# A change to a kernel

A Trainium2 kernel in Tile. Each change is traced through the code before it is run; then its result is given, and at the end why.

## The inputs

From the reference program:

~~~python
D_MODEL = 1024
BATCH = 1
SEQ = 512
DEPTH = 4
CHUNK = 64
N_MIXERS = 3
N_GLA = (DEPTH + 2) // 3
N_MLA = (DEPTH + 1) // 3
N_CONV = DEPTH // 3
ALPHA = (2 * DEPTH) ** 0.25
BETA = (8 * DEPTH) ** -0.25
LN_EPS = 1e-5
RMS_EPS = 1e-6
PLE_DIM = 256
D_FF = 4 * D_MODEL
MAX_OFFSET = 4096
GLA_HEADS = 4
GLA_DK = D_MODEL // 2 // GLA_HEADS
GLA_DV = D_MODEL // GLA_HEADS
GLA_GATE_RANK = 16
GLA_TAU = 16.0
GLA_HK = GLA_HEADS * GLA_DK
GLA_HV = GLA_HEADS * GLA_DV
GLA_SPLITS = [GLA_HK, 2 * GLA_HK, 2 * GLA_HK + GLA_HV, 2 * GLA_HK + GLA_HV + D_MODEL]
GLA_IN = 2 * GLA_HK + GLA_HV + D_MODEL + GLA_GATE_RANK
MLA_HEADS = 8
MLA_NOPE = 128
MLA_ROPE = 64
MLA_V = 128
MLA_Q_RANK = 256
MLA_KV_RANK = 256
MLA_IN = MLA_Q_RANK + MLA_KV_RANK + MLA_ROPE
ROPE_BASE = 10000.0
Q_BLOCK = 128
CONV_WIDTH = 3
kernel_name = 'hybrid_gla_mla_shortconv_deepnorm_trunk'
~~~

The reference program's inputs, by name, type and shape:

~~~text
x: float32 [1, 512, 1024]
p: float32 [4, 1, 512, 256]
positions: int32 [1, 512]
gla_w_in: float32 [2, 1024, 3088]
gla_w_gate_up: float32 [2, 16, 512]
gla_b_gate: float32 [2, 512]
gla_norm_g: float32 [2, 256]
gla_w_out: float32 [2, 1024, 1024]
mla_w_in: float32 [1, 1024, 576]
mla_q_norm: float32 [1, 256]
mla_kv_norm: float32 [1, 256]
mla_w_uq: float32 [1, 256, 1536]
mla_w_ukv: float32 [1, 256, 2048]
mla_w_out: float32 [1, 1024, 1024]
conv_w_in: float32 [1, 1024, 3072]
conv_w: float32 [1, 3, 1024]
conv_w_out: float32 [1, 1024, 1024]
ln_g: float32 [4, 2, 1024]
ln_b: float32 [4, 2, 1024]
mlp_w1: float32 [4, 1024, 4096]
mlp_w2: float32 [4, 4096, 1024]
ple_w_gate: float32 [4, 1024, 1024]
ple_w_proj: float32 [4, 256, 1024]
~~~

## The kernel

This version passes the check below.

~~~python
import math
from contextlib import ExitStack
import numpy as np
import concourse.bass as bass
import concourse.tile as tile
from concourse import mybir
from concourse._compat import with_exitstack
F32 = mybir.dt.float32
F32R = mybir.dt.float32r
I32 = mybir.dt.int32
AF = mybir.ActivationFunctionType
ALU = mybir.AluOpType
AX = mybir.AxisListType
ENG = mybir.EngineType
P = 128
T = 512
NT = T // P
D = 1024
KB = D // P
DEPTH = 4
ALPHA = (2 * DEPTH) ** 0.25
LN_EPS = 1e-5
RMS_EPS = 1e-6
GH = 4
TAU = 16.0
AHEAD = 1
LEVELS = (64, 32, 16, 8, 4, 2, 1)
MH = 8
NEG = -1.0e30
MAGIC = 12582912.0
PIECE = 512
def _pieces(x, bits, n):
    out = []
    for _ in range(n - 1):
        s = 2.0 ** (bits - 1 - math.floor(math.log2(abs(x))))
        c = math.floor(x * s) / s
        out.append(c)
        x -= c
    out.append(float(np.float32(x)))
    return out
@with_exitstack
def trunk(ctx: ExitStack, tc: tile.TileContext, I: dict, out: bass.AP, layers=range(DEPTH)):
    nc = tc.nc
    V, A, G, PE, SP = nc.vector, nc.scalar, nc.gpsimd, nc.tensor, nc.sync
    wraw = ctx.enter_context(tc.tile_pool(name="wraw", bufs=2))
    wspl = ctx.enter_context(tc.tile_pool(name="wspl", bufs=4))
    r8 = ctx.enter_context(tc.tile_pool(name="r8", bufs=10))
    xnp = ctx.enter_context(tc.tile_pool(name="xnp", bufs=4))
    t2 = ctx.enter_context(tc.tile_pool(name="t2", bufs=8))
    gbp = ctx.enter_context(tc.tile_pool(name="gbp", bufs=1))
    cp = ctx.enter_context(tc.tile_pool(name="cp", bufs=1))
    sm = ctx.enter_context(tc.tile_pool(name="sm", bufs=2))
    pp = ctx.enter_context(tc.tile_pool(name="pp", bufs=8, space=bass.MemoryType.PSUM))
    dp = ctx.enter_context(tc.tile_pool(name="dp", bufs=2, space=bass.MemoryType.DRAM))
    ctx.enter_context(tc.manual_schedule(engines={ENG.PE}))
    cnt = [0]
    def nm(s):
        cnt[0] += 1
        return f"{s}_{cnt[0]}"
    def ring(shape, dt=F32):
        return r8.tile(shape, dt, tag="r8", name=nm("r"))
    def tmp(dt=F32, shape=(P, T)):
        return t2.tile(list(shape), dt, tag="t2", name=nm("t"))
    def bank():
        return pp.tile([P, T], F32, tag="ps", name=nm("ps"))
    def small(n, tag, bufs=2):
        return sm.tile([P, n], F32, tag=tag, name=nm(tag), bufs=bufs)
    def f(ap):
        return ap.bitcast(F32)
    def split(h, l, src, pre=None):
        A.copy(h, src)
        return V.tensor_tensor(out=l, in0=src, in1=f(h), op=ALU.subtract)
    def wload(ap, n=2048):
        raw = wraw.tile([P, 2048], F32, tag="raw", name=nm("raw"))
        h = wspl.tile([P, 2048], F32R, tag="wh", name=nm("wh"))
        l = wspl.tile([P, 2048], F32R, tag="wl", name=nm("wl"))
        SP.dma_start(raw[:, :n], ap)
        for c in range(0, n, PIECE):
            split(h[:, c : c + PIECE], l[:, c : c + PIECE], raw[:, c : c + PIECE])
        return h, l
    def v3(pair, c):
        return tuple(t.rearrange("p (k c) -> p k c", c=c) for t in pair)
    def mm3(o, a, b, start, stop):
        (ah, al), (bh, bl) = a, b
        PE.matmul(o, ah, bh, start=start, stop=False)
        PE.matmul(o, ah, bl, start=False, stop=False)
        PE.matmul(o, al, bh, start=False, stop=stop)
    ident = cp.tile([P, P], F32, tag="ident", name="ident")
    masks = cp.tile([P, len(LEVELS) + 1, P], I32, tag="masks", name="masks")
    ones = cp.tile([P, P], F32R, tag="ones", name="ones")
    nhalf = cp.tile([P, 4], F32, tag="nhalf", name="nhalf")
    bgate = cp.tile([P, 2, 4], F32, tag="bgate", name="bgate")
    normg = cp.tile([P, 2, 2], F32, tag="normg", name="normg")
    convw = cp.tile([P, 3, KB], F32, tag="convw", name="convw")
    freq = cp.tile([P, 2], F32, tag="freq", name="freq")
    perm = cp.tile([P, P], F32R, tag="perm", name="perm")
    def load_constants():
        V.memset(nhalf, -0.5)
        V.memset(f(ones), 1.0)
        praw = tmp()[:, :P]
        for t, n in ((bgate, "gla_bg"), (ident, "c_ident"), (masks, "c_masks"), (normg, "gla_ng"), (convw, "conv_w"),
                     (freq, "c_freq"), (praw, "c_perm")):
            SP.dma_start(t, I[n])
        A.copy(perm, praw)
    pend = []
    def flush(n=None):
        k = len(pend) if n is None else min(n, len(pend))
        for _ in range(k):
            pend.pop(0)()
    def rstd_of(dst, src, n, scale, eps):
        V.tensor_scalar(out=dst, in0=src, scalar1=scale, scalar2=eps, op0=ALU.mult, op1=ALU.add)
        G.tensor_tensor(out=dst, in0=dst, in1=nhalf[:, :n], op=ALU.pow)
    def ln_half(z, st, hf):
        V.bn_stats(st[:, 6 * hf : 6 * hf + 6], z[:, hf * 512 : hf * 512 + 512])
    def ln_apply(z, st, gb):
        mv = small(2, "mv")
        V.bn_aggr(mv, st.rearrange("p (a b) -> p a b", b=6))
        rs = small(1, "rs")
        rstd_of(rs, mv[:, 1:2], 1, 1.0, LN_EPS)
        V.scalar_tensor_tensor(out=z, in0=z, scalar=mv[:, 0:1], in1=gb[:, 0, :], op0=ALU.subtract, op1=ALU.mult)
        V.scalar_tensor_tensor(out=z, in0=z, scalar=rs, in1=gb[:, 1, :], op0=ALU.mult, op1=ALU.add)
    def ln_tr(t, z, xh, xl):
        for c in range(2):
            ps = bank().rearrange("p (k q) -> p k q", q=P)
            for k in range(4):
                PE.transpose(ps[:, k, :], z[:, (c * 4 + k) * P : (c * 4 + k + 1) * P], ident)
            sl = slice(t * P, t * P + P)
            split(xh[c][:, :, sl], xl[c][:, :, sl], ps)
    def new_xT():
        xh = [ring([P, 4, T], F32R) for _ in range(2)]
        xl = [ring([P, 4, T], F32R) for _ in range(2)]
        return xh, xl
    def load_gb(i, j):
        gb = gbp.tile([P, 2, D], F32, tag="gb", name=nm("gb"))
        SP.dma_start(gb[:, 0, :], I["ln_g"][2 * i + j : 2 * i + j + 1, :].broadcast_to([P, D]))
        SP.dma_start(gb[:, 1, :], I["ln_b"][2 * i + j : 2 * i + j + 1, :].broadcast_to([P, D]))
        return gb
    def xk(x, k, sl=slice(None)):
        xh, xl = x
        return xh[k // 4][:, k % 4, sl], xl[k // 4][:, k % 4, sl]
    def stat_group(w, cb, x, nk=KB, sl=slice(None), o=None, hooks={}):
        ps = bank() if o is None else o
        for k in range(nk):
            if k in hooks:
                hooks[k]()
            c = slice(cb * P, cb * P + P)
            mm3(ps[:, sl], (w[0][:, k, c], w[1][:, k, c]), xk(x, k, sl), k == 0, k == nk - 1)
        return ps
    def nat_group(lhs, ws, t, hooks={}):
        ps = bank()
        n = len(ws) * 4
        for k in range(n):
            if k in hooks:
                hooks[k]()
            w = ws[k // 4]
            mm3(ps, lhs(k, t), (w[0][:, k % 4, :], w[1][:, k % 4, :]), k == 0, k == n - 1)
        return ps
    def add_norm(lhs, unit, xn, gb, scaled, pre=None):
        sts = [small(12, f"st{t}", 1) for t in range(NT)]
        new = []
        for hf in range(2):
            ws = [v3(wload(unit(hf, c)), 512) for c in range(2)]
            for t in range(NT):
                hk = pre(t) if hf == 0 and pre else {}
                if hf == 1 and t >= 2:
                    new = new or [new_xT()]
                    hk = {5: lambda t=t: ln_tr(t - 2, xn[t - 2], *new[0])}
                ps = nat_group(lhs, ws, t, hk)
                z = xn[t][:, hf * 512 : hf * 512 + 512]
                if scaled:
                    V.scalar_tensor_tensor(out=z, in0=z, scalar=ALPHA, in1=ps, op0=ALU.mult, op1=ALU.add)
                else:
                    V.tensor_tensor(out=z, in0=z, in1=ps, op=ALU.add)
                ln_half(xn[t], sts[t], hf)
                if hf == 1:
                    ln_apply(xn[t], sts[t], gb)
        return new[0]
    def out_proj(i, lhs, wname, j, xn, pre=None):
        return add_norm(lhs, lambda hf, c: I[wname][j, hf, c], xn, load_gb(i, 0), True, pre)
    def mlp(i, x, xn):
        def hidden_out(ps, hh, hl, fb):
            r = tmp()
            A.activation(r, ps, AF.Relu)
            A.activation(r, r, AF.Square)
            split(hh[:, fb, :], hl[:, fb, :], r)
        hid = {}
        def up(g):
            ws = [v3(wload(I["mlp_w1"][i, 2 * g + u]), 256) for u in range(2)]
            hh, hl = ring([P, 4, T], F32R), ring([P, 4, T], F32R)
            hid[g] = (hh, hl)
            if g > 0:
                for fb in range(4):
                    hidden_out(stat_group(ws[fb // 2], fb % 2, x), hh, hl, fb)
                return
            pss = [bank() for _ in range(4)]
            for half in range(2):
                for fb in range(4):
                    hk = {}
                    if half == 0 and fb in (1, 3):
                        hk = {2: lambda t=2 + fb // 2: ln_tr(t, xn[t], *x)}
                    stat_group(ws[fb // 2], fb % 2, x, sl=slice(half * 256, half * 256 + 256), o=pss[fb], hooks=hk)
                    if half == 1:
                        hidden_out(pss[fb], hh, hl, fb)
        def lhs_of(g):
            hs = [hid.pop(2 * g), hid.pop(2 * g + 1)]
            def lhs(k, t):
                s = slice(t * P, t * P + P)
                return tuple(h[:, k % 4, s] for h in hs[k // 4])
            return lhs
        def down(g):
            lhs = lhs_of(g)
            for hf in range(2):
                ws = [v3(wload(I["mlp_w2"][i, hf, 2 * g + c]), 512) for c in range(2)]
                for t in range(NT):
                    ps = nat_group(lhs, ws, t)
                    z = xn[t][:, hf * 512 : hf * 512 + 512]
                    if g == 0:
                        V.scalar_tensor_tensor(out=z, in0=z, scalar=ALPHA, in1=ps, op0=ALU.mult, op1=ALU.add)
                    else:
                        V.tensor_tensor(out=z, in0=z, in1=ps, op=ALU.add)
        up(0)
        up(1)
        for g in range(3):
            up(2 * g + 2)
            down(g)
            up(2 * g + 3)
        return add_norm(lhs_of(3), lambda hf, c: I["mlp_w2"][i, hf, 6 + c], xn, load_gb(i, 1), False)
    def ple(i, x, xn, last):
        pT = v3(wload(I["pT"][i], 1024), 512)
        wp = v3(wload(I["ple_proj"][i]), 1024)
        proj = [ring([P, 4, T]) for _ in range(2)]
        for db in range(KB):
            ps = bank()
            for k in range(2):
                c = slice(db * P, db * P + P)
                mm3(ps, (wp[0][:, k, c], wp[1][:, k, c]), (pT[0][:, k, :], pT[1][:, k, :]), k == 0, k == 1)
            A.copy(proj[db // 4][:, db % 4, :], ps)
            if db == 1:
                ln_tr(2, xn[2], *x)
            if db == 5:
                ln_tr(3, xn[3], *x)
        if not last:
            nh, nl = new_xT()
            xd = dp.tile([T, D], F32, tag="xd", name=nm("xd"))
        else:
            nh = nl = xd = None
        ins = None
        for db in range(KB):
            if db % 2 == 0:
                wg = v3(wload(I["ple_gate"][i, db // 2]), 256)
            xh, xl = xk(x, db)
            xs = tmp()
            V.tensor_tensor(out=xs, in0=f(xh), in1=f(xl), op=ALU.add)
            sg = tmp()
            if last and db == KB - 1:
                ps = bank()
                for q in range(2):
                    sl = slice(256 * q, 256 * q + 256)
                    stat_group(wg, db % 2, x, sl=sl, o=ps)
                for q in range(2):
                    sl = slice(256 * q, 256 * q + 256)
                    A.activation(sg[:, sl], ps[:, sl], AF.Sigmoid)
                    V.tensor_tensor(out=sg[:, sl], in0=sg[:, sl], in1=proj[db // 4][:, db % 4, sl], op=ALU.mult)
                    V.tensor_tensor(out=sg[:, sl], in0=sg[:, sl], in1=xs[:, sl], op=ALU.add)
                    SP.dma_start(out[db * P : db * P + P, sl], sg[:, sl])
                continue
            ps = stat_group(wg, db % 2, x)
            A.activation(sg, ps, AF.Sigmoid)
            V.tensor_tensor(out=sg, in0=sg, in1=proj[db // 4][:, db % 4, :], op=ALU.mult)
            V.tensor_tensor(out=sg, in0=sg, in1=xs, op=ALU.add)
            if last:
                SP.dma_start(out[db * P : db * P + P, :], sg)
                continue
            ins = split(nh[db // 4][:, db % 4, :], nl[db // 4][:, db % 4, :], sg)
            def back(sg=sg, db=db):
                ps = bank().rearrange("p (t q) -> p t q", q=P)
                for t in range(NT):
                    PE.transpose(ps[:, t, :], sg[:, t * P : t * P + P], ident)
                o = tmp()
                o3 = o.rearrange("p (t q) -> p t q", q=P)
                A.copy(o3, ps)
                SP.dma_start(xd.rearrange("(t p) d -> p t d", p=P)[:, :, db * P : db * P + P], o3)
            pend.append(back)
            if len(pend) > 2:
                flush(1)
        return (nh, nl), xd, ins
    def load_xn(xd, after):
        xn = []
        with tc.issue_after(after.ins):
            for t in range(NT):
                z = xnp.tile([P, D], F32, tag="xn", name=nm("xn"))
                A.dma_start(z, xd[t * P : t * P + P, :])
                xn.append(z)
        return xn
    def gla(i, j, x, xd, first=None):
        em, exps = [], []
        k4, q4, T4 = ring([P, GH, T]), ring([P, GH, T]), ring([P, GH, T])
        def load(name, u):
            return v3(wload(I[name][j, u]), 256)
        w = load("gla_k", 0) if first is None else v3(first[:2], 256)
        pss = [bank(), bank()]
        for k in range(KB):
            for h in range(2):
                c = slice(h * P, h * P + P)
                mm3(pss[h], (w[0][:, k, c], w[1][:, k, c]), xk(x, k), k == 0, k == KB - 1)
        for h in range(2):
            A.copy(k4[:, h, :], pss[h])
        if first is None:
            graw = wraw.tile([P, 2048], F32, tag="raw", name=nm("raw"))
            SP.dma_start(graw[:, :1536], I["gla_g"][j])
        else:
            graw = first[2]
        gs = wspl.tile([P, 2048], F32R, tag="wh", name=nm("wh"))
        ul = wspl.tile([P, 2048], F32R, tag="wl", name=nm("wl"))
        r32, s32 = (w[:, :1024].rearrange("p (n c) -> p n c", c=32) for w in (graw, gs))
        A.copy(s32[:, :, 0:16], r32[:, :, 0:16])
        V.tensor_tensor(out=s32[:, :, 16:32], in0=r32[:, :, 16:32], in1=f(s32[:, :, 0:16]), op=ALU.subtract)
        uc = slice(1024, 1536)
        split(gs[:, uc], ul[:, uc], graw[:, uc])
        ps = bank()
        g8 = gs[:, :1024].rearrange("p (k c) -> p k c", c=P)
        for k in range(KB):
            xh, xl = xk(x, k)
            PE.matmul(ps, g8[:, k, :], xh, start=k == 0, stop=False)
            PE.matmul(ps, g8[:, k, :], xl, start=False, stop=k == KB - 1)
        gh, gl = tmp(F32R), tmp(F32R)
        split(gh, gl, ps)
        flush()
        def gate_logs():
            for hh in range(GH):
                z = bank()
                c = slice(1024 + hh * P, 1024 + hh * P + P)
                mm3(z, (gs[:, c], ul[:, c]), (gh, gl), True, True)
                b = bgate[:, j, hh : hh + 1]
                e = tmp()
                A.activation(e, z, AF.Abs, bias=b)
                m = tmp()
                V.tensor_scalar(out=m, in0=z, scalar1=b, scalar2=0.0, op0=ALU.add, op1=ALU.min)
                last = A.activation(e, e, AF.Exp, scale=-1.0)
                em.append((e, m))
            with tc.issue_after(last.ins):
                for hh, (e, m) in enumerate(em):
                    last = A.activation(e, e, AF.Ln, bias=1.0)
                    V.tensor_tensor(out=m, in0=m, in1=e, op=ALU.subtract)
                    for t in range(NT):
                        s = slice(t * P, t * P + P)
                        V.tensor_tensor_scan(T4[:, hh, s], f(ones), m[:, s], 0.0, ALU.mult, ALU.add)
            exps.append(last)
        w = load("gla_k", 1)
        if first is not None:
            load_constants()
        for cb in range(2):
            A.copy(k4[:, 2 + cb, :], stat_group(w, cb, x))
            if cb == 0:
                gate_logs()
        Pd = ring([P, GH, NT, P])
        St = [ring([P, 2, 3, 256]) for _ in range(2)]
        def act_exp(o, a):
            with tc.issue_after(exps[0].ins):
                exps.append(A.activation(o, a, AF.Exp, scale=1.0 / TAU))
        def tt(ap, t):
            return ap[:, t * P : t * P + P]
        def bank3():
            return bank().rearrange("p (t q) -> p t q", q=P)
        def single(h, mi, factors):
            e = []
            def prep():
                hl = tmp(F32R), tmp(F32R)
                split(*hl, factors())
                e.extend(hl)
            def mm():
                ps = bank()
                for n, m in enumerate(e):
                    PE.matmul(ps, ones, m, start=n == 0, stop=n == 1)
                keep(h, mi, ps.rearrange("p (t q) -> p t q", q=P))
            return prep, mm
        def keep(h, mi, ps):
            V.copy_predicated(Pd[:, h], masks[:, mi, :].unsqueeze(1).broadcast_to([P, NT, P]), ps)
        def own(h):
            def factors():
                y = tmp()
                V.tensor_tensor(out=y, in0=q4[:, h, :], in1=k4[:, h, :], op=ALU.mult)
                return y
            return single(h, len(LEVELS), factors)
        def neighbour(h):
            def factors():
                e = tmp()[:, : T // 2]
                y = tmp()
                t2v, k2v, y2v = (a.rearrange("p (n c) -> p n c", c=2) for a in (T4[:, h, :], k4[:, h, :], y))
                G.tensor_tensor(out=e, in0=t2v[:, :, 1], in1=t2v[:, :, 0], op=ALU.subtract)
                act_exp(e, e)
                for c in range(2):
                    V.tensor_tensor(out=y2v[:, :, c], in0=k2v[:, :, 1 - c], in1=e, op=ALU.mult)
                V.tensor_tensor(out=y, in0=y, in1=q4[:, h, :], op=ALU.mult)
                return y
            return single(h, len(LEVELS) - 1, factors)
        def level(h, li):
            e = []
            def prep():
                b = LEVELS[li]
                nb = T // (2 * b)
                d = tmp()
                tv = T4[:, h, :].rearrange("p (n c b) -> p n c b", c=2, b=b)
                dv = d.rearrange("p (n c b) -> p n c b", c=2, b=b)
                ref = tv[:, :, 0, b - 1 : b].broadcast_to([P, nb, b])
                G.tensor_tensor(out=dv[:, :, 0, :], in0=ref, in1=tv[:, :, 0, :], op=ALU.subtract)
                G.tensor_tensor(out=dv[:, :, 1, :], in0=tv[:, :, 1, :], in1=ref, op=ALU.subtract)
                act_exp(d, d)
                kE = tmp()
                V.tensor_tensor(out=kE, in0=k4[:, h, :], in1=d, op=ALU.mult)
                qE = tmp()
                (G if li % 2 else V).tensor_tensor(out=qE, in0=q4[:, h, :], in1=d, op=ALU.mult)
                e.extend((kE, qE))
            def mm():
                ps = bank3()
                for t in range(NT):
                    PE.matmul(ps[:, t, :], tt(e[0], t), tt(e[1], t), start=True, stop=True)
                if li:
                    keep(h, li, ps)
                else:
                    A.copy(Pd[:, h], ps)
                    G.memset(Pd[64:128, h, :, 0:64], 0.0)
            return prep, mm
        def inter(h):
            e = {}
            def prep():
                e["g"] = small(3, "gend")
                t3 = T4[:, h, :].rearrange("p (t q) -> p t q", q=P)[:, 0:3, :]
                act_exp(e["g"], t3[:, :, P - 1])
                d = e["d"] = tmp()[:, : 3 * P]
                G.tensor_tensor(out=d.rearrange("p (t q) -> p t q", q=P),
                                in0=t3[:, :, P - 1 : P].broadcast_to([P, 3, P]), in1=t3, op=ALU.subtract)
                act_exp(d, d)
                V.tensor_tensor(out=d, in0=k4[:, h, : 3 * P], in1=d, op=ALU.mult)
            def turn():
                ps = bank()
                for t in range(3):
                    PE.transpose(tt(ps, t), tt(e["d"], t), ident)
                kI = e["k"] = tmp()[:, : 3 * P]
                A.copy(kI, ps[:, : 3 * P])
            def mm():
                st = St[h // 2][:, h % 2]
                for n in range(2):
                    ps = bank()
                    os = [(t, ps[:, t % 2 * 256 : t % 2 * 256 + 256]) for t in range(2 * n, min(2 * n + 2, 3))]
                    for t, o in os:
                        PE.matmul(o, tt(e["k"], t), v[t][:, h * 256 : h * 256 + 256], start=True, stop=True)
                    for t, o in os:
                        if t == 0:
                            A.copy(st[:, 0, :], o)
                        else:
                            V.scalar_tensor_tensor(out=st[:, t, :], in0=st[:, t - 1, :], scalar=e["g"][:, t : t + 1],
                                                   in1=o, op0=ALU.mult, op1=ALU.add)
            return [(prep, turn), (lambda: None, mm)]
        def q_in(h):
            def prep():
                eT = tmp()
                act_exp(eT, T4[:, h, :])
                V.tensor_tensor(out=q4[:, h, :], in0=q4[:, h, :], in1=eT, op=ALU.mult)
            return (lambda: None), prep
        items = []
        for h in range(GH):
            mine = [level(h, li) for li in range(len(LEVELS) - 1)] + [neighbour(h), own(h)]
            more = [(inter(h - 1), (2, 5))] if 0 < h < 3 else [(inter(2), (1, 3)), (inter(3), (4, 6))] if h == 3 else []
            for n, m in enumerate(mine):
                items.append(m)
                items += [it[at.index(n)] for it, at in more if n in at]
            items.append(q_in(h))
        prepped, done, groups = [0], [0], [0]
        def step(last=False):
            groups[0] += 1
            while done[0] < len(items) and (last or done[0] * 17 < groups[0] * len(items)):
                while prepped[0] < min(done[0] + 1 + AHEAD, len(items)):
                    items[prepped[0]][0]()
                    prepped[0] += 1
                items[done[0]][1]()
                done[0] += 1
        for u in range(2):
            w = load("gla_q", u)
            for cb in range(2):
                h = 2 * u + cb
                A.mul(q4[:, h, :], stat_group(w, cb, x), 128.0 ** -0.5)
                if h >= 2:
                    step()
        v = [xnp.tile([P, D], F32, tag="xn", name=nm("v")) for _ in range(NT)]
        for hf in range(2):
            ws = [v3(wload(I["gla_v"][j, hf, c]), 512) for c in range(2)]
            for t in range(NT):
                ps = nat_group(lambda k, t: xk(x, k, slice(t * P, t * P + P)), ws, t)
                vi = A.copy(v[t][:, hf * 512 : hf * 512 + 512], ps)
                step()
        r = [ring([P, 4, T]) for _ in range(2)]
        for u in range(4):
            w = load("gla_r", u)
            for cb in range(2):
                b = 2 * u + cb
                A.copy(r[b // 4][:, b % 4, :], stat_group(w, cb, x))
                step()
        step(True)
        for b in range(KB):
            rb = r[b // 4][:, b % 4, :]
            with tc.issue_after(exps[-1].ins):
                A.activation(rb, rb, AF.Silu)
            V.tensor_scalar(out=rb, in0=rb, scalar1=normg[:, j, b % 2 : b % 2 + 1], scalar2=None, op0=ALU.mult)
        if xd is None:
            xd = I["x"]
        xn = load_xn(xd, vi)
        oT = [None] * NT
        osc = {}
        def pv(t):
            ss = small(4, "ss")
            pss = []
            osc[t] = [tmp(), tmp()]
            for hp in range(2):
                ps = bank()
                pss.append(ps)
                for hh in range(2):
                    h = 2 * hp + hh
                    o = ps[:, hh * 256 : hh * 256 + 256]
                    if t:
                        PE.matmul(o, q4[:, h, t * P : t * P + P], St[hp][:, hh, t - 1, :], start=True, stop=False)
                    PE.matmul(o, Pd[:, h, t, :], v[t][:, h * 256 : h * 256 + 256], start=t == 0, stop=True)
                for hh in range(2):
                    h = 2 * hp + hh
                    o = ps[:, hh * 256 : hh * 256 + 256]
                    c = slice(hh * 256, hh * 256 + 256)
                    A.activation(osc[t][hp][:, c], o, AF.Square, accum_out=ss[:, h : h + 1])
            rs = small(4, "rs4")
            rstd_of(rs, ss, 4, 1.0 / 256, RMS_EPS)
            for hp in range(2):
                o = osc[t][hp]
                for hh in range(2):
                    h = 2 * hp + hh
                    c = slice(hh * 256, hh * 256 + 256)
                    V.tensor_scalar(out=o[:, c], in0=pss[hp][:, c], scalar1=rs[:, h : h + 1], scalar2=None, op0=ALU.mult)
        def gate(t):
            oT[t] = ring([P, 2, KB, P], F32R)
            for c in range(2):
                ps = bank().rearrange("p (k q) -> p k q", q=P)
                for k in range(4):
                    PE.transpose(ps[:, k, :], osc[t][c][:, k * P : k * P + P], ident)
                y = tmp()
                y3 = y.rearrange("p (k q) -> p k q", q=P)
                V.tensor_tensor(out=y3, in0=ps, in1=r[c][:, :, t * P : t * P + P], op=ALU.mult)
                split(oT[t][:, 0, c * 4 : c * 4 + 4, :], oT[t][:, 1, c * 4 : c * 4 + 4, :], y3)
        def pre(t):
            if t == 0:
                pv(0)
                pv(1)
                pv(2)
                gate(0)
                pv(3)
                gate(1)
                return {4: lambda: gate(2)}
            return {4: lambda: gate(3)} if t == 1 else {}
        return out_proj(i, lambda k, t: (oT[t][:, 0, k, :], oT[t][:, 1, k, :]), "gla_out", j, xn, pre), xn
    def mla(i, x, xd, dep):
        gq = gbp.tile([P, 2, D], F32, tag="gb", name=nm("gq"))
        gain = gq[:, 0, 0:512]
        SP.dma_start(gq[:, 0, 0:512], I["mla_gain"][0:1, :].broadcast_to([P, 512]))
        posi = gq[:, 0, 512:1024].bitcast(I32)
        SP.dma_start(posi, I["pos"].broadcast_to([P, T]))
        misc = ring([P, 2, T])
        COS, SIN = misc[:, 0, :], misc[:, 1, :]
        ws = [v3(wload(I["mla_c"][c]), 512) for c in range(2)]
        cn = []
        cT = (ring([P, 4, T], F32R), ring([P, 4, T], F32R))
        def c_tr(t):
            ps = bank().rearrange("p (k q) -> p k q", q=P)
            for k in range(4):
                PE.transpose(ps[:, k, :], cn[t][:, k * P : k * P + P], ident)
            sl = slice(t * P, t * P + P)
            split(cT[0][:, :, sl], cT[1][:, :, sl], ps)
        for t in range(NT):
            hk = {6: lambda t=t: c_tr(t - 1)} if t else {5: flush}
            ps = nat_group(lambda k, t: xk(x, k, slice(t * P, t * P + P)), ws, t, hk)
            ss = small(2, "ss2")
            o = tmp()
            for c in range(2):
                cc = slice(c * 256, c * 256 + 256)
                sq = A.activation(o[:, cc], ps[:, cc], AF.Square, accum_out=ss[:, c : c + 1])
            rs = small(2, "rs2")
            rstd_of(rs, ss, 2, 1.0 / 256, RMS_EPS)
            for c in range(2):
                cc = slice(c * 256, c * 256 + 256)
                V.scalar_tensor_tensor(out=o[:, cc], in0=ps[:, cc], scalar=rs[:, c : c + 1], in1=gain[:, cc],
                                       op0=ALU.mult, op1=ALU.mult)
            cn.append(o)
        wk = v3(wload(I["mla_kr"], 1024), 128)
        ps_kr = stat_group(wk, 0, x, hooks={6: lambda: c_tr(3)})
        with tc.issue_after(dep.ins):
            V.tensor_copy(SIN, posi)
            V.tensor_scalar(out=SIN, in0=SIN, scalar1=freq[:, 0:1], scalar2=None, op0=ALU.mult)
            V.tensor_scalar(out=COS, in0=SIN, scalar1=1.0 / (2 * math.pi), scalar2=MAGIC, op0=ALU.mult, op1=ALU.add)
            V.tensor_scalar(out=COS, in0=COS, scalar1=MAGIC, scalar2=None, op0=ALU.subtract)
            for c in _pieces(2 * math.pi, 8, 4):
                V.scalar_tensor_tensor(out=SIN, in0=COS, scalar=-c, in1=SIN, op0=ALU.mult, op1=ALU.add)
            tp = float(np.float32(2 * math.pi))
            pi = float(np.nextafter(np.float32(math.pi), np.float32(0)))
            V.tensor_scalar(out=COS, in0=SIN, scalar1=pi, scalar2=-tp, op0=ALU.is_gt, op1=ALU.mult)
            V.tensor_tensor(out=SIN, in0=SIN, in1=COS, op=ALU.add)
            V.tensor_scalar(out=COS, in0=SIN, scalar1=-pi, scalar2=tp, op0=ALU.is_lt, op1=ALU.mult)
            V.tensor_tensor(out=SIN, in0=SIN, in1=COS, op=ALU.add)
            V.tensor_scalar(out=SIN, in0=SIN, scalar1=pi, scalar2=-pi, op0=ALU.min, op1=ALU.max)
            V.scalar_tensor_tensor(out=COS, in0=SIN, scalar=-1.0, in1=SIN, op0=ALU.mult, op1=ALU.max)
            V.tensor_scalar(out=COS, in0=COS, scalar1=-1.0, scalar2=math.pi / 2, op0=ALU.mult, op1=ALU.add)
            with tc.issue_after(sq.ins):
                A.activation(COS, COS, AF.Sin)
                A.activation(SIN, SIN, AF.Sin)
            V.tensor_scalar(out=SIN, in0=SIN, scalar1=freq[:, 1:2], scalar2=None, op0=ALU.mult)
        def rope(dst, ps, scale):
            h, l, y = tmp(F32R), tmp(F32R), tmp()
            A.mul(h, ps, scale)
            V.scalar_tensor_tensor(out=l, in0=ps, scalar=scale, in1=f(h), op0=ALU.mult, op1=ALU.subtract)
            V.scalar_tensor_tensor(out=y, in0=ps, scalar=scale, in1=COS, op0=ALU.mult, op1=ALU.mult)
            def fin():
                sw = bank()
                PE.matmul(sw, perm, h, start=True, stop=False)
                PE.matmul(sw, perm, l, start=False, stop=True)
                z = tmp()
                V.tensor_tensor(out=z, in0=sw, in1=SIN, op=ALU.mult)
                V.tensor_tensor(out=y, in0=y, in1=z, op=ALU.add)
                for rows, dh, dl in dst:
                    split(dh[rows], dl[rows], y[rows])
            pend.append(fin)
        kr = ring([P, 4, T], F32R)
        V.memset(f(kr[64:128, 0:2, :]), 0.0)
        V.memset(f(kr[0:64, 2:4, :]), 0.0)
        rope([(slice(64 * e, 64 * e + 64), kr[:, 2 * e, :], kr[:, 2 * e + 1, :]) for e in range(2)], ps_kr, 1.0)
        def lat_group(w, cb, b0):
            ps = bank()
            for k in range(2):
                c = slice(cb * P, cb * P + P)
                mm3(ps, (w[0][:, k, c], w[1][:, k, c]), (cT[0][:, b0 + k, :], cT[1][:, b0 + k, :]), k == 0, k == 1)
            return ps
        wv = v3(wload(I["mla_uv"]), 1024)
        v = [xnp.tile([P, D], F32, tag="xn", name=nm("v")) for _ in range(NT)]
        def values(t):
            for hf in range(2):
                ps = bank()
                for k in range(2):
                    c = slice(hf * 512, hf * 512 + 512)
                    s = slice(t * P, t * P + P)
                    mm3(ps, (cT[0][:, 2 + k, s], cT[1][:, 2 + k, s]), (wv[0][:, k, c], wv[1][:, k, c]), k == 0, k == 1)
                dst = v[t][:, hf * 512 : hf * 512 + 512]
                vi = A.copy(dst, ps)
            return vi
        for t in range(NT - 1):
            values(t)
            if t == 1:
                flush()
        qs = 192.0 ** -0.5
        qr = ring([P, 4, T], F32R), ring([P, 4, T], F32R)
        wr = v3(wload(I["mla_uqr"], 1024), 512)
        def q_rope(b):
            rope([(slice(0, P), qr[0][:, b, :], qr[1][:, b, :])], lat_group(wr, b, 0), qs)
        q_rope(0)
        wq = v3(wload(I["mla_uqn"]), 1024)
        wk = v3(wload(I["mla_uk"]), 1024)
        prob, probT, obank, heads = {}, {}, {}, {}
        def head(h):
            qk = heads[h] = ring([P, 4, T], F32R)
            ps = lat_group(wq, h, 0)
            A.mul(qk[:, 0, :], ps, qs)
            V.scalar_tensor_tensor(out=qk[:, 1, :], in0=ps, scalar=qs, in1=f(qk[:, 0, :]), op0=ALU.mult, op1=ALU.subtract)
            split(qk[:, 2, :], qk[:, 3, :], lat_group(wk, h, 2))
        def score(h, t):
            ps = bank()
            n = (t + 1) * P
            sl = slice(t * P, t * P + P)
            qk, e = heads[h], h % 2 * 2
            mm3(ps[:, :n], (qk[:, 0, sl], qk[:, 1, sl]), (qk[:, 2, :n], qk[:, 3, :n]), True, False)
            mm3(ps[:, :n], tuple(a[:, h // 2, sl] for a in qr), (kr[:, e, :n], kr[:, e + 1, :n]), False, True)
            V.memset(ps[0:64, n - 64 : n], NEG)
            mx = small(1, "mx", 4)
            V.tensor_reduce(out=mx, in_=ps[:, :n], axis=AX.X, op=ALU.max, negate=True)
            e = tmp()
            sme = small(1, "sme", 4)
            A.activation(e[:, :n], ps[:, :n], AF.Exp, bias=mx, accum_out=sme)
            V.reciprocal(sme, sme)
            V.tensor_scalar(out=e[:, :n], in0=e[:, :n], scalar1=sme, scalar2=None, op0=ALU.mult)
            prob[h, t] = e
        items = [(h, t) for h in range(MH) for t in range(NT)]
        head(0)
        flush()
        head(1)
        for n in range(3):
            score(*items[n])
        vi = values(NT - 1)
        head(2)
        xn = load_xn(xd, vi)
        oT = {}
        def ptr(h, t):
            e = prob.pop((h, t))
            ps = bank()
            for s in range(t + 1):
                PE.transpose(ps[:, s * P : s * P + P], e[:, s * P : s * P + P], ident)
            pt = tmp()
            n = (t + 1) * P
            if t % 2:
                A.copy(pt[:, :n], ps[:, :n])
            else:
                V.tensor_copy(pt[:, :n], ps[:, :n])
            probT[h, t] = pt
        def pvm(h, t):
            if t == 0:
                obank[h] = bank()
            o = obank[h]
            pt = probT.pop((h, t))
            for s in range(t + 1):
                PE.matmul(o[:, t * P : t * P + P], v[s][:, h * P : h * P + P], pt[:, s * P : s * P + P],
                          start=s == 0, stop=s == t)
            if t == NT - 1:
                if h % 2 == 0:
                    oT[h // 2] = ring([P, 4, T], F32R)
                split(oT[h // 2][:, h % 2, :], oT[h // 2][:, 2 + h % 2, :], obank.pop(h))
        def advance(n):
            if n < len(items):
                score(*items[n])
                if n % NT == 3 and 2 < n // NT + 2 < MH:
                    head(n // NT + 2)
                if n % 8 == 4 and n // 8 < 3:
                    q_rope(n // 8 + 1)
                if n % 8 == 6:
                    flush()
            if 0 <= n - 3 < len(items):
                ptr(*items[n - 3])
            if 0 <= n - 5 < len(items):
                pvm(*items[n - 5])
        for n in range(3, len(items) + 2):
            advance(n)
        def pre(t):
            return {n + 1: lambda n=n: advance(len(items) + 2 + n) for n in range(3)} if t == 0 else {}
        def lhs(k, t):
            s = slice(t * P, t * P + P)
            return oT[k // 2][:, k % 2, s], oT[k // 2][:, 2 + k % 2, s]
        return out_proj(i, lhs, "mla_out", 0, xn, pre), xn
    def conv(i, x, xd):
        oT = []
        xn = None
        for u in range(4):
            wc = [v3(wload(I["conv_in"][s, u]), 256) for s in range(1)]
            if u % 2 == 0:
                oT.append((ring([P, 4, T], F32R), ring([P, 4, T], F32R)))
            ct, zt = [], []
            for cb in range(2):
                ps = stat_group(wc[0], cb, x)
                c = tmp()
                ci = A.copy(c, ps)
                ct.append(c)
                flush()
            wu = v3(wload(I["conv_in"][1, u]), 256)
            for cb in range(2):
                b = 2 * u + cb
                ps = stat_group(wu, cb, x)
                y = ct[cb]
                V.tensor_tensor(out=y, in0=y, in1=ps, op=ALU.mult)
                z = tmp()
                V.tensor_scalar(out=z, in0=y, scalar1=convw[:, 2, b : b + 1], scalar2=None, op0=ALU.mult)
                for d in (1, 2):
                    V.scalar_tensor_tensor(out=z[:, d:], in0=y[:, : T - d], scalar=convw[:, 2 - d, b : b + 1],
                                           in1=z[:, d:], op0=ALU.mult, op1=ALU.add)
                zt.append(z)
            wb = v3(wload(I["conv_in"][2, u]), 256)
            for cb in range(2):
                b = 2 * u + cb
                ps = stat_group(wb, cb, x)
                z = zt[cb]
                V.tensor_tensor(out=z, in0=z, in1=ps, op=ALU.mult)
                split(oT[b // 4][0][:, b % 4, :], oT[b // 4][1][:, b % 4, :], z)
            if u == 2:
                xn = load_xn(xd, ci)
        def lhs(k, t):
            s = slice(t * P, t * P + P)
            return oT[k // 4][0][:, k % 4, s], oT[k // 4][1][:, k % 4, s]
        return out_proj(i, lhs, "conv_out", 0, xn), xn
    x = new_xT()
    first = wraw.tile([P, 2048], F32, tag="raw", name="raw_first")
    fh = wspl.tile([P, 2048], F32R, tag="wh", name="wh_first")
    fl = wspl.tile([P, 2048], F32R, tag="wl", name="wl_first")
    raws = [tmp() for _ in range(KB)]
    for k0, k1 in ((0, 1), (1, 2), (2, 4), (4, 6), (6, 8)):
        c = slice(256 * k0, 256 * k1)
        SP.dma_start(first[:, c], I["gla_k"][0, 0][:, c])
        split(fh[:, c], fl[:, c], first[:, c])
        for k in range(k0, k1):
            SP.dma_start(raws[k], I["xT"][k // 4][:, k % 4 * T : k % 4 * T + T])
        for k in range(k0, k1):
            split(x[0][k // 4][:, k % 4, :], x[1][k // 4][:, k % 4, :], raws[k])
    graw = wraw.tile([P, 2048], F32, tag="raw", name="raw_gate")
    SP.dma_start(graw[:, :1536], I["gla_g"][0])
    xd, dep = None, None
    layers = list(layers)
    for i in layers:
        if i % 3 == 0:
            xln, xn = gla(i, i // 3, x, xd if xd is not None else I["x"], (fh, fl, graw) if i == 0 else None)
        elif i % 3 == 1:
            xln, xn = mla(i, x, xd if xd is not None else I["x"], dep)
        else:
            xln, xn = conv(i, x, xd if xd is not None else I["x"])
        x2 = mlp(i, xln, xn)
        x, xd, dep = ple(i, x2, xn, i == layers[-1])
def _stat(w, cols=256):
    w = np.asarray(w)
    k, n = w.shape
    return w.reshape(k // P, P, n // cols, cols).transpose(2, 1, 0, 3).reshape(n // cols, P, -1)
def _mov(w):
    w = np.asarray(w)
    k, n = w.shape
    return w.reshape(k // 512, 4, P, n // 512, 512).transpose(3, 0, 2, 1, 4).reshape(n // 512, k // 512, P, 2048)
def _kblk(w):
    w = np.asarray(w)
    k, n = w.shape
    return w.reshape(k // P, P, n).transpose(1, 0, 2).reshape(P, -1)
def _layout(a):
    a = {k: np.asarray(v) for k, v in a.items()}
    o = {}
    x = a["x"][0]
    o["x"] = x
    o["xT"] = x.T.reshape(2, 4, P, T).transpose(0, 2, 1, 3).reshape(2, P, 2048)
    o["pT"] = np.stack([_kblk(p[0].T) for p in a["p"]])
    o["pos"] = a["positions"]
    gi = a["gla_w_in"]
    o["gla_q"] = np.stack([_stat(w[:, 0:512]) for w in gi])
    o["gla_k"] = np.stack([_stat(w[:, 512:1024]) for w in gi])
    o["gla_v"] = np.stack([_mov(w[:, 1024:2048]) for w in gi])
    o["gla_r"] = np.stack([_stat(w[:, 2048:3072]) for w in gi])
    g = []
    for w, up in zip(gi, a["gla_w_gate_up"]):
        pad = np.zeros((P, 512), np.float32)
        pad[:16] = up
        pad[16:32] = up
        g.append(np.concatenate([_kblk(np.tile(w[:, 3072:3088], (1, 8))), pad], axis=1))
    o["gla_g"] = np.stack(g)
    o["gla_bg"] = a["gla_b_gate"].reshape(2, 4, P).transpose(2, 0, 1)
    o["gla_ng"] = a["gla_norm_g"].reshape(2, 2, P).transpose(2, 0, 1)
    o["gla_out"] = np.stack([_mov(w) for w in a["gla_w_out"]])
    mi = a["mla_w_in"][0]
    o["mla_c"] = _mov(mi[:, 0:512])[0]
    o["mla_kr"] = _kblk(np.tile(mi[:, 512:576], (1, 2)))
    o["mla_gain"] = np.concatenate([a["mla_q_norm"], a["mla_kv_norm"]], axis=1)
    uq = a["mla_w_uq"][0].reshape(256, MH, 192)
    o["mla_uqn"] = _kblk(uq[:, :, :128].reshape(256, 1024))
    o["mla_uqr"] = _kblk(uq[:, :, 128:].reshape(256, 512))
    ukv = a["mla_w_ukv"][0].reshape(256, MH, 256)
    o["mla_uk"] = _kblk(ukv[:, :, :128].reshape(256, 1024))
    o["mla_uv"] = _kblk(ukv[:, :, 128:].reshape(256, 1024))
    o["mla_out"] = np.stack([_mov(w) for w in a["mla_w_out"]])
    ci = a["conv_w_in"][0]
    o["conv_in"] = np.stack([_stat(ci[:, 1024:2048]), _stat(ci[:, 2048:3072]), _stat(ci[:, 0:1024])])
    o["conv_w"] = a["conv_w"][0].reshape(3, KB, P).transpose(2, 0, 1)
    o["conv_out"] = np.stack([_mov(w) for w in a["conv_w_out"]])
    o["ln_g"] = a["ln_g"].reshape(8, D)
    o["ln_b"] = a["ln_b"].reshape(8, D)
    o["mlp_w1"] = np.stack([_stat(w) for w in a["mlp_w1"]])
    o["mlp_w2"] = np.stack([_mov(w) for w in a["mlp_w2"]])
    o["ple_gate"] = np.stack([_stat(w) for w in a["ple_w_gate"]])
    o["ple_proj"] = np.stack([_kblk(w) for w in a["ple_w_proj"]])
    o.update(_consts())
    return {k: np.ascontiguousarray(v) for k, v in o.items()}
def _consts():
    o = {"c_ident": np.eye(P, dtype=np.float32)}
    s, t = np.meshgrid(np.arange(P), np.arange(P), indexing="ij")
    m = np.zeros((P, len(LEVELS) + 1, P), np.int32)
    m[:, -1, :] = s == t
    for n, b in enumerate(LEVELS):
        pair = (s // (2 * b) == t // (2 * b)) & (s // b != t // b)
        m[:, n, :] = pair & (s < t) if b == 64 else pair
    o["c_masks"] = m
    j = np.arange(P)
    inv = (10000.0 ** (-np.arange(32) * 2.0 / 64)).astype(np.float32)
    o["c_freq"] = np.stack([inv[j % 32], np.where(j % 64 < 32, -1.0, 1.0)], axis=1).astype(np.float32)
    pm = np.zeros((P, P), np.float32)
    pm[j ^ 32, j] = 1.0
    o["c_perm"] = pm
    return o
def build(nc, arrays, layers=range(DEPTH)):
    I = {}
    for name, a in arrays.items():
        I[name] = nc.dram_tensor(f"in_{name}", a.shape, mybir.dt.from_np(a.dtype), kind="ExternalInput").ap()
    out = nc.dram_tensor("out_0_dram", (D, T), F32, kind="ExternalOutput").ap()
    with tile.TileContext(nc) as tc:
        trunk(tc, I, out, layers)
def kernel(**inputs):
    import concourse.bacc as bacc
    from concourse.bass_utils import run_bass_kernel_spmd
    nc = bacc.Bacc("TRN2", target_bir_lowering=False, num_devices=1)
    arrays = _layout(inputs)
    build(nc, arrays)
    r = run_bass_kernel_spmd(nc, [{f"in_{k}": v for k, v in arrays.items()}], core_ids=[0])
    return np.ascontiguousarray(r.results[0]["out_0_dram"].T).reshape(1, T, D)
~~~

## The check

Each version is built for the chip and then run in the instruction-level simulator with its race detector on. The run must end, and the outputs must be finite and agree with the reference within bounds. A version can fail by a data race, a semaphore race, a deadlock, NaN or inf, wrong values, a read of memory that it has not written, or a refusal by the build. The simulator fills memory that was never written with NaN and refuses most reads of bytes that still belong to an earlier tile. Tile gives a tile its slot at its first write; tiles of one tag take their slots in the order in which the code first writes them, while other ready work may be reordered; a deadlock over slots is found when the kernel is built.

## Change 1, to the kernel above

~~~diff
--- before.py
+++ after.py
@@ -316,21 +316,26 @@
         A.copy(s32[:, :, 0:16], r32[:, :, 0:16])
         V.tensor_tensor(out=s32[:, :, 16:32], in0=r32[:, :, 16:32], in1=f(s32[:, :, 0:16]), op=ALU.subtract)
         uc = slice(1024, 1536)
-        split(gs[:, uc], ul[:, uc], graw[:, uc])
+        A.copy(gs[0:64, uc], graw[0:64, uc])
+        A.copy(ul[64:128, uc], graw[64:128, uc])
+        V.tensor_tensor(out=gs[64:128, uc], in0=graw[64:128, uc], in1=f(ul[64:128, uc]), op=ALU.subtract)
         ps = bank()
         g8 = gs[:, :1024].rearrange("p (k c) -> p k c", c=P)
         for k in range(KB):
             xh, xl = xk(x, k)
             PE.matmul(ps, g8[:, k, :], xh, start=k == 0, stop=False)
             PE.matmul(ps, g8[:, k, :], xl, start=False, stop=k == KB - 1)
-        gh, gl = tmp(F32R), tmp(F32R)
-        split(gh, gl, ps)
+        gm = tmp(F32R)
+        A.copy(gm, ps)
+        for r0 in (32, 96):
+            rows = slice(r0, r0 + 32)
+            V.tensor_tensor(out=gm[rows], in0=ps[rows], in1=f(gm[rows]), op=ALU.subtract)
         flush()
         def gate_logs():
             for hh in range(GH):
                 z = bank()
                 c = slice(1024 + hh * P, 1024 + hh * P + P)
-                mm3(z, (gs[:, c], ul[:, c]), (gh, gl), True, True)
+                PE.matmul(z, gs[:, c], gm, start=True, stop=True)
                 b = bgate[:, j, hh : hh + 1]
                 e = tmp()
                 A.activation(e, z, AF.Abs, bias=b)
@@ -608,7 +613,7 @@
                 A.activation(COS, COS, AF.Sin)
                 A.activation(SIN, SIN, AF.Sin)
             V.tensor_scalar(out=SIN, in0=SIN, scalar1=freq[:, 1:2], scalar2=None, op0=ALU.mult)
-        def rope(dst, ps, scale):
+        def rope(put, ps, scale):
             h, l, y = tmp(F32R), tmp(F32R), tmp()
             A.mul(h, ps, scale)
             V.scalar_tensor_tensor(out=l, in0=ps, scalar=scale, in1=f(h), op0=ALU.mult, op1=ALU.subtract)
@@ -620,13 +625,10 @@
                 z = tmp()
                 V.tensor_tensor(out=z, in0=sw, in1=SIN, op=ALU.mult)
                 V.tensor_tensor(out=y, in0=y, in1=z, op=ALU.add)
-                for rows, dh, dl in dst:
-                    split(dh[rows], dl[rows], y[rows])
+                put(y)
             pend.append(fin)
-        kr = ring([P, 4, T], F32R)
-        V.memset(f(kr[64:128, 0:2, :]), 0.0)
-        V.memset(f(kr[0:64, 2:4, :]), 0.0)
-        rope([(slice(64 * e, 64 * e + 64), kr[:, 2 * e, :], kr[:, 2 * e + 1, :]) for e in range(2)], ps_kr, 1.0)
+        kr = ring([P, 2, T], F32R)
+        rope(lambda y: split(kr[:, 0, :], kr[:, 1, :], y), ps_kr, 1.0)
         def lat_group(w, cb, b0):
             ps = bank()
             for k in range(2):
@@ -652,8 +654,18 @@
         qs = 192.0 ** -0.5
         qr = ring([P, 4, T], F32R), ring([P, 4, T], F32R)
         wr = v3(wload(I["mla_uqr"], 1024), 512)
+        top, low = slice(0, 64), slice(64, 128)
         def q_rope(b):
-            rope([(slice(0, P), qr[0][:, b, :], qr[1][:, b, :])], lat_group(wr, b, 0), qs)
+            even, odd = (qr[b // 2][:, 2 * (b % 2) + e, :] for e in range(2))
+            def put(y):
+                x = tmp(F32R)
+                A.copy(even[top], y[top])
+                A.copy(x[low], y[low])
+                V.tensor_tensor(out=x[top], in0=y[top], in1=f(even[top]), op=ALU.subtract)
+                V.tensor_tensor(out=odd[low], in0=y[low], in1=f(x[low]), op=ALU.subtract)
+                SP.dma_start(even[low], x[top])
+                SP.dma_start(odd[top], x[low])
+            rope(put, lat_group(wr, b, 0), qs)
         q_rope(0)
         wq = v3(wload(I["mla_uqn"]), 1024)
         wk = v3(wload(I["mla_uk"]), 1024)
@@ -668,9 +680,10 @@
             ps = bank()
             n = (t + 1) * P
             sl = slice(t * P, t * P + P)
-            qk, e = heads[h], h % 2 * 2
+            qk = heads[h]
             mm3(ps[:, :n], (qk[:, 0, sl], qk[:, 1, sl]), (qk[:, 2, :n], qk[:, 3, :n]), True, False)
-            mm3(ps[:, :n], tuple(a[:, h // 2, sl] for a in qr), (kr[:, e, :n], kr[:, e + 1, :n]), False, True)
+            for p in range(2):
+                PE.matmul(ps[:, :n], qr[h // 4][:, h % 4, sl], kr[:, p, :n], start=False, stop=p == 1)
             V.memset(ps[0:64, n - 64 : n], NEG)
             mx = small(1, "mx", 4)
             V.tensor_reduce(out=mx, in_=ps[:, :n], axis=AX.X, op=ALU.max, negate=True)
@@ -827,10 +840,7 @@
     o["gla_r"] = np.stack([_stat(w[:, 2048:3072]) for w in gi])
     g = []
     for w, up in zip(gi, a["gla_w_gate_up"]):
-        pad = np.zeros((P, 512), np.float32)
-        pad[:16] = up
-        pad[16:32] = up
-        g.append(np.concatenate([_kblk(np.tile(w[:, 3072:3088], (1, 8))), pad], axis=1))
+        g.append(np.concatenate([_kblk(np.tile(w[:, 3072:3088], (1, 8))), np.tile(up, (8, 1))], axis=1))
     o["gla_g"] = np.stack(g)
     o["gla_bg"] = a["gla_b_gate"].reshape(2, 4, P).transpose(2, 0, 1)
     o["gla_ng"] = a["gla_norm_g"].reshape(2, 2, P).transpose(2, 0, 1)
~~~

### Trace

1. Inventory.
 - Gate up-projection split: `gs[:, uc]` and `ul[:, uc]` (tags wh, wl) are written by partition halves.
 - Gate activations: `gh, gl` become one tile `gm` (tag t2), with two 32-row subtractions from PSUM `ps`.
 - `gate_logs`: three matmuls become one over 128 rows.
 - `rope`: the `dst` list becomes a callback `put`.
 - `kr`: shape [P, 4, T] becomes [P, 2, T] (tag r8), and two memsets go.
 - `q_rope`: new `put` with a tile `x` (t2), half-partition copies, and two `SP.dma_start` calls from SBUF to SBUF.
 - `score`: three rope matmuls become two.
 - `_layout`: the gate pad becomes `np.tile(up, (8, 1))`.

2. Does the packed gate product equal the former one? The input columns are tiled 8 times, and `r32` views them in groups of 32. Columns 0:16 of a group hold the rounded part and 16:32 the remainder. With 128 columns per k block, `ps` rows 0-15 are high·x and 16-31 low·x, repeated in rows 32-63, 64-95 and 96-127. `for r0 in (32, 96)` leaves rows 0-31 and 64-95 as rounded g, and rows 32-63 and 96-127 as remainders. `gs` rows 0-63 hold up's high part. Rows 64-127 hold raw minus `ul`, the low part. The 128-row sum gives uh·gh + uh·gl + ul·gh + ul·gl. `np.tile(up, (8, 1))` is [128, 512], and each 16-row block is up. The algebra closes, with one small term more than before.

3. Are the bytes written before they are read? `ul[0:64, uc]` is no longer written. Its only reader was `mm3(z, (gs[:, c], ul[:, c]), ...)`, which is gone. The subtraction reads `ul[64:128, uc]`, written by the preceding copy. `gs[:, c]` is covered by the Scalar half and the Vector half. Tile tracks these as dependencies between engines.

4. Are the operands legal? `V.tensor_tensor(out=gm[rows], in0=ps[rows], in1=f(gm[rows]), ...)` has one PSUM input and one SBUF input, both starting at 32 or both at 96, and the output has the same rows. It is an in-place, equal-pattern operation in fp32. The 64-row copies start at 0 or 64. Nothing here is out of rule.

5. Slots of t2 around `gate_logs`: `gm` is one tile where two were held. For heads 0-3, e and m need 8 slots. With `gm` and `praw` live, e0..m2 fill the pool. `praw` goes after `A.copy(perm, praw)`, and `gm` goes after the z matmul of head 3, which precedes the e of head 3. No cycle arises, and the demand is below that of the former version.

6. K rope: `mla_kr` is tiled twice over 64 columns, so y rows 0-63 and 64-127 are equal. `split(kr[:, 0, :], kr[:, 1, :], y)` writes both planes over all 128 rows. Nothing is left that the removed memsets used to zero: `score` reads `kr[:, p, :n]` for p = 0, 1 only. The tile is smaller than the tag's slot, so it fits.

7. Q indexing. For b = 0, `even, odd` are `qr[0][:, 0]` and `qr[0][:, 1]`. For b = 1 they are `qr[0][:, 2]` and `[:, 3]`. For b = 3 they are `qr[1][:, 2]` and `[:, 3]`. `score` reads `qr[h // 4][:, h % 4, sl]`: head 0 gives [0][0], head 3 gives [0][3], head 7 gives [1][3]. These agree with h = 2b + e.

8. Q contents. For the even head, top rows are rounded y[top], and low rows receive `x[top]` = y[top] − high. For the odd head, top rows receive `x[low]` = rounded y[low], and low rows receive y[low] − x[low]. Against kr plane 0 this gives qh·kh + ql·kh, and against plane 1 qh·kl + ql·kl. The values are right if the moves run. The local `x` inside `put` shadows the layer input only there.

9. Slots in `put`: at n = 6, `h, l, y`, e3, e4, e5, pt1 and pt2 fill 8 slots. e6 and z take the slots of h and l after the two `perm` matmuls, which PE issues after score 6 and which do not need e6. x is first written after `y` has absorbed z, so z's slot is free. pt3 can take y's slot after the copies and the two subtractions. No cycle is seen. For the r8 pool, `qr[1]` is now first written at the flush of n = 14, later than before, so pressure does not rise.

10. Order of use: `q_rope(1)` is issued at n = 4 and flushed at n = 6, while head 2 is scored from n = 8. The DMAs into `even[low]` and `odd[top]` are accesses that Tile tracks, so the matmul of `score` waits for their semaphores. x is held until both DMAs have read it.

11. Are the two DMAs legal for their queue? The lines are `SP.dma_start(even[low], x[top])` and `SP.dma_start(odd[top], x[low])`. `even` and `odd` are slices of `qr = ring([P, 4, T], F32R), ring([P, 4, T], F32R)`, so the destination dtype is float32r. `x = tmp(F32R)`, so the source is float32r as well. Equal dtypes suggest a plain copy. The Trainium skill's page "DMA: Bandwidth & Descriptors" says otherwise: a float32r source counts as float32, so a transfer into a float32r destination is always a cast. It also says that a cast during DMA belongs to the GpSimd software path only, and that this limit is enforced at build time. `SP = nc.sync` is the hardware path. No `bitcast(F32)` through `f(...)` is on either operand.

12. Does some other line show a float32r DMA on this queue? The loads go to `raw`, `graw`, `raws`, `gb`, `gq`, `z` and `praw`, all F32 or an I32 view. The float32r `perm` is loaded as `praw` in F32 and then copied by `A.copy(perm, praw)`. The stores come from F32 tiles. So the two new lines are the only DMAs whose destination is F32R, and nothing printed exempts them. They are traced for i = 1 at the first `flush()` after `head(0)`, for b = 0.

13. Weighing. The gate packing, the kr planes, the head indexing and the slots all close. The DMA pair meets a rule that is checked while the kernel is being built, before any simulation, and on every schedule. The builder's own check is not printed, which leaves some doubt; were it absent, the values would come out right. The forecast is that the build refuses `SP.dma_start(even[low], x[top])` as a casting DMA on a hardware queue.

Verdict before the run: the build refuses it (chance of passing: 10 in 100).

### Result

The version was refused by the build.

~~~text
ValueError: only gpsimd can initiate dmas that cast (dtypes that differ, or float32r to float32r), but attempted to cast in_=AP(tensor=Tile(name='t_731_5347', shape=VecI64([128, 512]), dtype=dt.float32r, base_partition=0, manual_sbuf_range=None, manual_base_name=None, donated_from=None), offset=0, ap=[[512, 64], [1, 512]], const_val=None, runtime_checks=(), dep_tracking_offset=None) to out=AP(tensor=Tile(name='r_711_5275', shape=VecI64([128, 4, 512]), dtype=dt.float32r, base_partition=0, manual_sbuf_range=None, manual_base_name=None, donated_from=None), offset=131072, ap=[[2048, 64], [1, 512]], const_val=None, runtime_checks=(), dep_tracking_offset=None)
  line 698, in mla: flush()
  line 109, in flush: pend.pop(0)()
  line 628, in fin: put(y)
  line 666, in put: SP.dma_start(even[low], x[top])
~~~

## Trying a fix

Step 11 found this: `t_731_5347` is `x[top]`, `r_711_5275` at offset 131072 = 64 × 2048 is `even[low]`, both float32r. The move can stay on `SP` with both operands seen as float32; `odd[top]` carries the same slip, so both lines get `f(...)`.

~~~diff
--- before.py
+++ after.py
@@ -664,6 +664,6 @@
                 V.tensor_tensor(out=x[top], in0=y[top], in1=f(even[top]), op=ALU.subtract)
                 V.tensor_tensor(out=odd[low], in0=y[low], in1=f(x[low]), op=ALU.subtract)
-                SP.dma_start(even[low], x[top])
-                SP.dma_start(odd[top], x[low])
+                SP.dma_start(f(even[low]), f(x[top]))
+                SP.dma_start(f(odd[top]), f(x[low]))
             rope(put, lat_group(wr, b, 0), qs)
         q_rope(0)
~~~

With float32 on both sides the DMA is a plain byte copy, and the bytes of `x` were already rounded by Scalar or Vector. `V.memset(f(ones), 1.0)` shows a float32 view feeding a float32r matmul. The risk left is a fault the refusal hid: a t2 deadlock around `z` and `x` in the later flushes. Counting eight slots, `h` and `l` free after the `perm` matmuls, so no cycle appears. A pass is likely. Chance of passing: 86 in 100.

The patched version passed the check.

The run confirms that the float32 view on both operands removes the refusal. It also shows that the forecast's t2 deadlock does not arise; nothing was run on a chip. The patch cures the fault: the transfers stay on `SP` as plain byte copies, no order is added and nothing of the change is given up. The second line, `SP.dma_start(odd[top], x[low])`, had the same slip and was mended unseparated from the first, so no run tested it alone.

## Why change 1 failed

The rule that decides is the builder's: only gpsimd may start a DMA that casts, and float32r to float32r counts as a cast although the two dtypes are equal. The Trainium skill's page "DMA: Bandwidth & Descriptors" ties the cast to the GpSimd path as well. Before the change `q_rope` wrote `qr` only through `split`, on Scalar and Vector, so no DMA had a float32r destination.

On a chip. The build refuses this version, so no program exists and nothing reaches a chip.

The trace in hindsight. The forecast was right; step 11 decided it, by the float32r dtypes on an `SP` queue, and step 12 rightly found that these are the only DMAs into F32R tiles.

Step 12's list of loads is incomplete. It leaves out `first` and the constants `bgate`, `ident`, `masks`, `normg`, `convw` and `freq`; `masks` is an I32 tile, not a view, and the others are F32. None is F32R, so its conclusion stands. Step 5 counts the slots of the first layer; on the second gla layer there is no `praw`, but `flush()` runs two pending `back` calls there, each of which writes a t2 tile `o` between `gm` and the first `e`.

Step 13's doubt about the unprinted builder check is settled by the message. The patched version keeps the packed gate, the kr planes and the slot order, and it passes, so these work under the check.

To carry over. When a change adds a DMA, check the issuing queue and the dtypes of both views: dtypes that differ count as a cast, and so does float32r to float32r, and only gpsimd may start a cast. Where both sides are float32r and the bytes are already rounded, a float32 view of both operands makes it a plain copy.
